# A change to a kernel

A Trainium2 kernel in Tile for eight cores. Each change is traced through the code before it is run; then its result is given, and at the end why.

## The inputs

From the reference program:

~~~python
D_MODEL = 1024
BATCH = 1
SEQ = 256
DEPTH = 1
HEAD_DIM = 64
N_HEADS_SB = 8
N_HEADS_MOBA = 8
D_SB = N_HEADS_SB * HEAD_DIM
D_MOBA = N_HEADS_MOBA * HEAD_DIM
SB_Q_BLOCK = 128
MOBA_BLOCK = 256
MOBA_TOPK = 3
MOBA_Q_CHUNK = 16
REL_BUCKETS = 32
REL_MAX_DIST = 128
N_EXPERTS = 32
TOP_K = 4
D_EXPERT = D_MODEL
SWIGLU_LIMIT = 7.0
SWIGLU_ALPHA = 1.702
RMS_EPS = 1e-6
IN_SPLIT_POINTS = (D_SB, 2 * D_SB, 3 * D_SB, 3 * D_SB + D_MOBA, 3 * D_SB + 2 * D_MOBA, 3 * D_SB + 3 * D_MOBA, 3 * D_SB + 3 * D_MOBA + D_MODEL)
D_IN_PROJ = 3 * D_SB + 3 * D_MOBA + 2 * D_MODEL
kernel_name = "hybrid_stickbreak_moba_moe_block"
_gather_blocks = jax.vmap(jax.vmap(lambda blk, idx: blk[idx]))
_drawn_inputs = setup_float32
def setup_float32(seed: int = 0) -> dict:
    key = jax.random.key(0)
    ks = jax.random.split(key, 15)
    f32 = jnp.float32
    nrm = lambda k, shape, s: jax.random.normal(k, shape, f32) * s
    return {
        "x": nrm(ks[0], (BATCH, SEQ, D_MODEL), 1.0),
        "norm_mix_g": 1.0 + nrm(ks[1], (DEPTH, D_MODEL), 0.02),
        "w_in": nrm(ks[2], (DEPTH, D_MODEL, D_IN_PROJ), D_MODEL ** -0.5),
        "w_proj_sb": nrm(ks[3], (DEPTH, D_SB, D_MODEL), D_SB ** -0.5),
        "w_proj_moba": nrm(ks[4], (DEPTH, D_MOBA, D_MODEL), D_MOBA ** -0.5),
        "w_out": nrm(ks[5], (DEPTH, D_MODEL, D_MODEL), D_MODEL ** -0.5),
        "rel_bias": nrm(ks[6], (REL_BUCKETS, N_HEADS_MOBA), 0.5),
        "norm_ffn_g": 1.0 + nrm(ks[7], (DEPTH, D_MODEL), 0.02),
        "w_router": nrm(ks[8], (DEPTH, D_MODEL, N_EXPERTS), D_MODEL ** -0.5),
        "b_router": nrm(ks[9], (DEPTH, N_EXPERTS), 0.01),
        "w_gate_up": nrm(ks[10], (DEPTH, N_EXPERTS, D_MODEL, 2 * D_EXPERT), D_MODEL ** -0.5),
        "b_gate_up": nrm(ks[11], (DEPTH, N_EXPERTS, 2 * D_EXPERT), 0.02),
        "w_down": nrm(ks[12], (DEPTH, N_EXPERTS, D_EXPERT, D_MODEL), D_EXPERT ** -0.5),
        "b_down": nrm(ks[13], (DEPTH, N_EXPERTS, D_MODEL), 0.02),
        "norm_final_g": 1.0 + nrm(ks[14], (D_MODEL,), 0.02),
    }
def setup_float32(seed=0):
    import zlib
    import numpy as np
    out = dict(_drawn_inputs(seed))
    spreads = {}
    factors = {'b_gate_up': 5.383, 'b_down': 6.134, 'norm_final_g': 2.876}
    for name, (base, spread) in spreads.items():
        noise = np.random.default_rng([zlib.crc32(name.encode()), seed]).standard_normal(out[name].shape)
        drawn = base * np.exp(spread * noise) if base else spread * noise
        out[name] = __import__('jax').numpy.asarray(drawn.astype(out[name].dtype))
    for name, factor in factors.items():
        out[name] = (out[name] * factor).astype(out[name].dtype)
    return out
def setup_inputs():
    return {k: jnp.asarray(v).astype(jnp.bfloat16) for k, v in setup_float32(0).items()}
~~~

## The kernel

This version passes the check below. Parts that the changes do not touch are left out, as marked.

~~~python
import math
import numpy as np
import ml_dtypes
import concourse.bass as bass
from concourse import mybir
# ... lines 6 to 11 stand in the diff
G8 = [list(range(8))]
C8 = ("core_a", "core_b", "hbm")
NEG = -1.0e30
NW = 32
CAP = 64
DEPTH = 3
HPT = BF
def input_shard_spec():
    return {
        "w_gate_up": (None, C8, None, None),
        "b_gate_up": (None, C8, None),
        "w_down": (None, C8, None, None),
        "b_down": (None, C8, None),
        "w_proj_sb": (None, None, C8),
        "w_proj_moba": (None, None, C8),
        "w_out": (None, C8, None),
        "rel_bias": (None, C8),
    }
def _buckets():
    n = np.arange(256)
    nf = np.maximum(n, 1).astype(np.float32)
    large = 16 + (np.log(nf / np.float32(16)) / np.float32(math.log(8)) * np.float32(16)).astype(np.int32)
    large = np.minimum(large, 31)
    return np.where(n < 16, n, large)
def _consts():
    i = np.arange(128)
    ident = np.eye(128, dtype=np.float32)
    ntri = -(i[:, None] >= i[None, :]).astype(np.float32)
    iota = np.broadcast_to(np.arange(1, CAP + 1, dtype=np.float32)[None, :], (128, CAP))
    flip = np.ascontiguousarray(ident[::-1])
    m = np.arange(32)
    rsum = np.concatenate([((i[:, None] % 16) * 2 + a == m[None, :]) for a in range(2)], axis=1).astype(np.float32)
    cb = np.concatenate([ident, ntri, flip, iota, rsum], axis=1).astype(ml_dtypes.bfloat16)
    oh = np.zeros((33, 384), np.float32)
    b = _buckets()
    for j in range(256):
# ... lines 48 to 53 stand in the diff
    cb_np, oh_np = _consts()
    cb_d = nc.inline_tensor(cb_np, name="cb_const")
    oh_d = nc.inline_tensor(oh_np, name="oh_const")
    pid = nc.partition_id()
    w_in = ins["w_in"]
    x = ins["x"]
    with tc.sbuf_pool(name="wpool", bufs=NW) as wpool, tc.sbuf_pool(name="main", bufs=1) as sb:
        xs = sb.tile([128, 2, 1024], BF, name="xs", tag="A4")
        wi = sb.tile([128, 8, 640], BF, name="wi", tag="D10")
        cb = sb.tile([128, 512], BF, name="cb")
        grm = sb.tile([8, 128], BF, name="grm")
        grf = sb.tile([8, 128], BF, name="grf")
        gm = sb.tile([128, 8], F32, name="gm")
        gf = sb.tile([128, 8], F32, name="gf")
        rb = sb.tile([33, 1], BF, name="rb")
        oh = sb.tile([33, 384], BF, name="oh")
        wv = w_in[0].rearrange("(k p) c -> p k c", p=128)
        def wi_load(eng, src, dst, n=64):
            eng.dma_start(out=wi[:, :, dst:dst + n], in_=wv[:, :, bass.ds(pid * n + src, n)])
        nc.vector.memset(rb[:], 1.0)
        nc.sync.dma_start(out=xs[:, 0, :], in_=x[0, 0:128, :])
        nc.scalar.dma_start(out=cb[:], in_=cb_d[:, :])
        nc.gpsimd.dma_start(out=grm[:], in_=ins["norm_mix_g"][0].rearrange("(k p) -> k p", p=128))
        nc.sync.dma_start(out=xs[:, 1, :], in_=x[0, 128:256, :])
        nc.gpsimd.dma_start(out=rb[0:32, :], in_=ins["rel_bias"][:, :])
# ... lines 79 to 82 left out
        wi_load(nc.sync, 2048, 192)
        wi_load(nc.sync, 1024, 256)
        wi_load(nc.sync, 2560, 320)
        wi_load(nc.sync, 3072, 384, 128)
        wi_load(nc.sync, 4096, 512, 128)
        ident = cb[:, 0:128]
        ntri = cb[:, 128:256]
        flip = cb[:, 256:384]
        iota = cb[:, 384:448]
        rsum = cb[:, 448:512].rearrange("p (a m) -> p a m", a=2)
        der = sb.tile([128, 4, 128], BF, name="der")
        nones, ones, zmask, tris = (der[:, n, :] for n in range(4))
        identf = sb.tile([128, 128], F32, name="identf")
        bo = sb.tile([128, 4, 32], F32, name="bo")
        bo1 = sb.tile([128, 32], F32, name="bo1")
        nc.vector.memset(nones, -1.0)
        nc.vector.memset(ones, 1.0)
        def derived():
            nc.gpsimd.tensor_scalar(out=zmask, in0=ntri, scalar1=-NEG, scalar2=None, op0=A.mult)
            nc.gpsimd.tensor_scalar(out=tris, in0=ntri, scalar1=1.0, scalar2=None, op0=A.add)
# ... lines 103 to 110 stand in the diff
        gnb = sb.tile([128, 256], BF, name="gnb")
        brb = sb.tile([32, 32], BF, name="brb")
        bgu = sb.tile([4, 2048], BF, name="bgu")
        bdn = sb.tile([4, 1024], BF, name="bdn")
        def late_loads():
            nc.sync.dma_start(out=wp[0:64], in_=ins["w_proj_sb"][0].rearrange("(r p) c -> p r c", p=64))
            nc.sync.dma_start(out=wp[64:128], in_=ins["w_proj_moba"][0].rearrange("(r p) c -> p r c", p=64))
            nc.sync.dma_start(out=wo[:], in_=ins["w_out"][0])
        def late_pool_loads():
            nc.gpsimd.dma_start(out=grf[:], in_=ins["norm_ffn_g"][0].rearrange("(k p) -> k p", p=128))
            nc.gpsimd.dma_start(out=wr[:], in_=ins["w_router"][0].rearrange("(k p) e -> p k e", p=128))
            nc.gpsimd.dma_start(out=xo[:], in_=x[0, bass.ds(pid * 32, 32)].rearrange("t (v f) -> v t f", v=4))
            nc.gpsimd.dma_start(out=gfb[:], in_=ins["norm_ffn_g"][0].rearrange("(v f) -> v f", v=4).unsqueeze(1).broadcast_to([4, 32, 256]))
            nc.gpsimd.dma_start(out=gnb[:], in_=ins["norm_final_g"][:].rearrange("(v f) -> v f", v=4).unsqueeze(1).broadcast_to([4, 32, 256]))
            nc.gpsimd.dma_start(out=brb[:], in_=ins["b_router"][0:1, :].broadcast_to([32, 32]))
            nc.gpsimd.dma_start(out=bgu[:], in_=ins["b_gate_up"][0])
            nc.gpsimd.dma_start(out=bdn[:], in_=ins["b_down"][0])
        wch = {}
        stream = []
        def wload(key, src, shape):
            t = wpool.tile(shape, BF, name="wt", tag="w")
            d = nc.sync.dma_start(out=t[:], in_=src)
            if len(stream) >= DEPTH:
                tc.add_manual_dep(d.ins, stream[-DEPTH].ins.name, mybir.DependencyInfo(mybir.DependencyClass.Sync, mybir.DependencyReason.DATA))
            stream.append(d)
            wch[key] = t
        def load_gu(e):
            gu = ins["w_gate_up"][0, e].rearrange("(k p) c -> p k c", p=128)
            for k in range(8):
                wload(("g", e, k), gu[:, k, :], [128, 2048])
        def load_dn(e):
            dn = ins["w_down"][0, e].rearrange("(k p) c -> p k c", p=128)
            if e == 3:
                for v in range(4):
                    wload(("d", e, v), dn[:, :, v * 256:(v + 1) * 256], [128, 8, 256])
                return
            for u in range(2):
                for f4 in range(2):
                    wload(("d", e, u, f4), dn[:, 4 * f4:4 * f4 + 4, u * 512:(u + 1) * 512], [128, 4, 512])
        late_loads()
        for e in ("g0", "g1", "d0", "g2", "d1"):
            (load_gu if e[0] == "g" else load_dn)(int(e[1]))
        tiny = sb.tile([1, 8], F32, name="tiny")
        nc.vector.memset(tiny[:], 0.0)
        nc.scalar.activation(tiny[:, 0:1], tiny[:, 1:2], AF.Softplus)
        onesf = sb.tile([128, 128], F32, name="onesf")
# ... lines 157 to 162 stand in the diff
        gall = sb.tile([128, 2, 32], F32, name="gall")
        with tc.psum_pool(name="psA", bufs=8) as ps, tc.collective(replica_groups=G8, shared_outs=[yall[:], hx[:], hall[:], gall[:]], sems=4) as cc:
            def pst(n, dt=F32, p=128):
                return ps.tile([p, n], dt, name="pt", tag="ps")
            xnT = sb.tile([128, 8, 256], BF, name="xnT", tag="C4")
            sq = sb.tile([128, 1024], BF, name="sq", tag="sq")
            ss = sb.tile([128, 2], F32, name="ss")
            rx = sb.tile([128, 2], F32, name="rx")
            for a in range(2):
                nc.scalar.activation(sq[:], xs[:, a, :], AF.Square, scale=1.0 / 32, accum_out=ss[:, a:a + 1])
            g_t = pst(8, BF)
            nc.tensor.transpose(g_t[:], grm[:], ident[0:8, 0:8])
            nc.vector.tensor_copy(gm[:], g_t[:])
            for a in range(2):
                for k4 in range(2):
                    tp = pst(512, BF)
                    for k in range(4):
                        nc.tensor.transpose(tp[:, k * 128:(k + 1) * 128], xs[:, a, (k4 * 4 + k) * 128:(k4 * 4 + k + 1) * 128], ident)
                    nc.vector.tensor_tensor(out=xnT[:, k4 * 4:k4 * 4 + 4, a * 128:(a + 1) * 128], in0=tp[:].rearrange("p (k t) -> p k t", k=4), in1=gm[:, k4 * 4:k4 * 4 + 4].unsqueeze(2).broadcast_to([128, 4, 128]), op=A.mult)
            nc.gpsimd.tensor_scalar(out=ss[:], in0=ss[:], scalar1=1e-6, scalar2=None, op0=A.add)
            powx = nc.gpsimd.tensor_tensor(out=rx[:], in0=ss[:], in1=mh[:], op=A.pow)
            dg = sb.tile([128, 256], F32, name="dg")
            for a in range(2):
                nc.vector.tensor_scalar(out=dg[:, a * 128:(a + 1) * 128], in0=ident, scalar1=rx[:, a:a + 1], scalar2=None, op0=A.mult)
            tb_ps = pst(512)
# ... lines 188 to 195 left out
            with tc.issue_after(tload.ins):
                late_pool_loads()
            q_ps, k_ps = pst(256), pst(256)
            v_ps = pst(256)
            for k in range(8):
                nc.tensor.matmul(q_ps[:], lhsT=wi[:, k, 0:128], rhs=xnT[:, k, :], start=k == 0, stop=k == 7)
            rb_ps = pst(256)
# ... lines 203 to 209 left out
            nc.vector.scalar_tensor_tensor(out=qT[:], in0=q_ps[:], scalar=0.125, in1=rB[:], op0=A.mult, op1=A.mult)
            nc.vector.tensor_tensor(out=kT[:], in0=k_ps[:], in1=rB[:], op=A.mult)
            z_ps = pst(512)
            blk = [(0, 0), (0, 1), (1, 1)]
            for i, (kb, qb) in enumerate(blk):
                o = z_ps[:, i * 128:(i + 1) * 128]
                diag = kb == qb
                nc.tensor.matmul(o, lhsT=kT[0:64, kb * 128:(kb + 1) * 128], rhs=qT[0:64, qb * 128:(qb + 1) * 128], start=i == 0, stop=not diag, skip_group_check=True)
                if diag:
                    nc.tensor.matmul(o, lhsT=ident, rhs=zmask, start=False, stop=True, skip_group_check=True)
            s_ps = pst(512)
            nc.tensor.matmul(s_ps[:, 0:128], lhsT=qT[64:128, 0:128], rhs=kT[64:128, 0:128], start=True, stop=False, skip_group_check=True)
            nc.tensor.matmul(s_ps[:, 128:384], lhsT=qT[64:128, 128:256], rhs=kT[64:128, :], start=False, stop=False, skip_group_check=True)
# ... lines 223 to 227 left out
            for a in range(2):
                vp = v_ps[:, a * 128:(a + 1) * 128]
                nc.vector.tensor_scalar(out=vt[:, a, :], in0=vp, scalar1=rx[:, a:a + 1], scalar2=None, op0=A.mult)
                nc.vector.scalar_tensor_tensor(out=vl[:, a, :], in0=vp, scalar=rx[:, a:a + 1], in1=vt[:, a, :], op0=A.mult, op1=A.subtract)
# ... lines 232 to 238 left out
            for s_, last in ((sp, False), (spl, True)):
                nc.tensor.matmul(z_ps[:, 0:128], lhsT=ntri, rhs=s_[:, 0:128], start=False, stop=last, skip_group_check=True)
                nc.tensor.matmul(z_ps[:, 128:256], lhsT=ntri, rhs=s_[:, 128:256], start=False, stop=False, skip_group_check=True)
                nc.tensor.matmul(z_ps[:, 128:256], lhsT=nones, rhs=s_[:, 256:384], start=False, stop=last, skip_group_check=True)
                nc.tensor.matmul(z_ps[:, 256:384], lhsT=ntri, rhs=s_[:, 256:384], start=False, stop=last, skip_group_check=True)
            nc.tensor.matmul(s_ps[:, 0:128], lhsT=flip, rhs=toep[:, 128:256], start=False, stop=True, skip_group_check=True)
            nc.tensor.matmul(s_ps[:, 128:384], lhsT=flip, rhs=toep[:], start=False, stop=True, skip_group_check=True)
# ... lines 246 to 249 left out
            for a, (lo, hi) in enumerate(rng):
                nc.vector.tensor_reduce(out=mx[:, a:a + 1], in_=s_ps[:, lo:hi], axis=AX.X, op=A.max, negate=True)
                nc.scalar.activation(pr[:, lo:hi], s_ps[:, lo:hi], AF.Exp, bias=mx[:, a:a + 1], accum_out=sm[:, a:a + 1])
            at = sb.tile([128, 384], BF, name="at")
# ... lines 254 to 258 left out
            for a, (lo, hi) in enumerate(rng):
                nc.vector.tensor_scalar(out=pr[:, lo:hi], in0=pr[:, lo:hi], scalar1=sm[:, a:a + 1], scalar2=None, op0=A.mult)
            pT_ps = pst(384, BF)
            for i in range(3):
                nc.tensor.transpose(pT_ps[:, i * 128:(i + 1) * 128], pr[:, i * 128:(i + 1) * 128], ident)
            pT = sb.tile([128, 384], BF, name="pT")
            nc.vector.tensor_copy(pT[:], pT_ps[:])
            y_ps = pst(256)
            y2_ps = pst(256)
            for n, (v_, a_) in enumerate(((vt, at), (vl, at), (vt, atl))):
                nc.tensor.matmul(y_ps[0:64, 0:256], lhsT=v_[:, 0, 0:64], rhs=a_[:, 0:256], start=n == 0, stop=n == 2, skip_group_check=True)
                nc.tensor.matmul(y_ps[0:64, 128:256], lhsT=v_[:, 1, 0:64], rhs=a_[:, 256:384], start=False, stop=n == 2, skip_group_check=True)
            for n, v_ in enumerate((vt, vl)):
                nc.tensor.matmul(y2_ps[64:128, 0:256], lhsT=v_[:, 0, 64:128], rhs=pT[:, 0:256], start=n == 0, stop=n == 1, skip_group_check=True)
                nc.tensor.matmul(y2_ps[64:128, 128:256], lhsT=v_[:, 1, 64:128], rhs=pT[:, 256:384], start=False, stop=n == 1, skip_group_check=True)
# ... lines 274 to 276 left out
            inc = cc.remote_dma_broadcast_einops(yall[:], yT[:], remote_sem=cc.sems[0], repeat="R p f -> S p R f")
            cc.wait_inc(cc.sems[0], inc, acquire=[yall[:]])
            g_ps = pst(512)
# ... lines 280 to 282 left out
            ge = sb.tile([128, 512], F32, name="ge", tag="E2")
            nc.vector.tensor_tensor(out=ge[:].rearrange("p (m t) -> p m t", m=2), in0=g_ps[:].rearrange("p (m t) -> p m t", m=2), in1=rB[:].unsqueeze(1).broadcast_to([128, 2, 256]), op=A.mult)
            nc.scalar.activation(ge[:], ge[:], AF.Tanh, scale=0.5)
            m_ps = pst(256)
            m2_ps = pst(256)
            for r in range(8):
                nc.tensor.matmul(m_ps[:], lhsT=wp[0:64, r, :], rhs=yall[0:64, r, :], start=r == 0, stop=r == 7)
                nc.tensor.matmul(m2_ps[:], lhsT=wp[64:128, r, :], rhs=yall[64:128, r, :], start=r == 0, stop=r == 7)
# ... lines 291 to 293 left out
            nc.vector.scalar_tensor_tensor(out=mg[:], in0=ge[:, 0:256], scalar=1.0, in1=m_ps[:], op0=A.add, op1=A.mult)
            nc.vector.scalar_tensor_tensor(out=mg2[:], in0=ge[:, 256:512], scalar=1.0, in1=m2_ps[:], op0=A.add, op1=A.mult)
            mL = sb.tile([128, 256], BF, name="mL")
            nc.vector.tensor_tensor(out=mg[:], in0=mg[:], in1=mg2[:], op=A.add)
            nc.scalar.copy(mT[:], mg[:])
            nc.vector.tensor_tensor(out=mL[:], in0=mg[:], in1=mT[:], op=A.subtract)
            hp = sb.tile([128, 4, 2, 256], HPT, name="hp", tag="C4")
            for hh in range(2):
                for a in range(2):
                    o_ps = pst(512)
                    nc.tensor.matmul(o_ps[:], lhsT=mT[:, a:a + 255:2], rhs=wo[:, hh * 512:(hh + 1) * 512], start=True, stop=False)
                    nc.tensor.matmul(o_ps[:], lhsT=mL[:, a:a + 255:2], rhs=wo[:, hh * 512:(hh + 1) * 512], start=False, stop=True)
# ... lines 306 to 309 left out
            inc = cc.remote_dma_broadcast_einops(hx[:], hp[:].rearrange("p v a f -> p (v a f)"), remote_sem=cc.sems[1], rearrange="R (S p) f -> S (R p) f", sizes={"p": 16})
            cc.wait_inc(cc.sems[1], inc, acquire=[hx[:]])
            hr_ps = pst(256)
            for v in range(4):
                for a in range(2):
                    nc.tensor.matmul(hr_ps[v * 32:(v + 1) * 32, :], lhsT=rsum[:, a, :], rhs=hx[:, v * 512 + a * 256:v * 512 + a * 256 + 256], start=a == 0, stop=a == 1, tile_position=(0, v * 32), skip_group_check=True)
            gf_t = pst(8, BF)
            nc.tensor.transpose(gf_t[:], grf[:], ident[0:8, 0:8])
            nc.vector.tensor_copy(gf[:], gf_t[:])
            wrf = sb.tile([128, 8, 32], F32, name="wrf")
            nc.gpsimd.tensor_tensor(out=wrf[:], in0=wr[:], in1=gf[:].unsqueeze(2).broadcast_to([128, 8, 32]), op=A.mult)
            h = sb.tile([128, 256], F32, name="h")
            nc.vector.scalar_tensor_tensor(out=h[:], in0=hr_ps[:], scalar=0.5, in1=xo[:], op0=A.mult, op1=A.add)
            ssh = sb.tile([128, 1], F32, name="ssh")
            nc.scalar.activation(sq[:, 0:256], h[:], AF.Square, accum_out=ssh[:])
            hT_ps = pst(256)
            for b in range(2):
                nc.tensor.transpose(hT_ps[:, b * 128:(b + 1) * 128], h[:, b * 128:(b + 1) * 128], identf[:])
            rh_ps = pst(1)
            nc.tensor.matmul(rh_ps[:], lhsT=bo[:].rearrange("p v t -> p (v t)"), rhs=ssh[:], start=True, stop=True)
            rh = sb.tile([128, 1], F32, name="rh")
            nc.vector.tensor_scalar(out=rh[:], in0=rh_ps[:], scalar1=1e-6, scalar2=None, op0=A.add)
            nc.gpsimd.tensor_tensor(out=rh[:], in0=rh[:], in1=mh[:, 0:1], op=A.pow)
            hn = sb.tile([128, 256], BF, name="hn")
            hT = sb.tile([128, 256], F32, name="hT")
            nc.vector.tensor_copy(hT[:], hT_ps[:])
            nc.vector.scalar_tensor_tensor(out=hn[:], in0=h[:], scalar=rh[:, 0:1], in1=gfb[:], op0=A.mult, op1=A.mult)
            inch = 0
            for v in range(4):
                inch += cc.remote_dma_broadcast_einops(hall[:, :, v * 256:(v + 1) * 256], hn[v * 32:(v + 1) * 32, :], remote_sem=cc.sems[2], repeat="R (p a) f -> S (R p) a f", sizes={"a": 2, "p": 16})
            l_ps = pst(32)
            for k in range(8):
                lo = k % 2 * 128 + k // 2 * 32
                nc.tensor.matmul(l_ps[0:32, :], lhsT=hT[:, lo:lo + 32], rhs=wrf[:, k, :], start=k == 0, stop=k == 7)
            lg = sb.tile([32, 32], F32, name="lg")
            nc.vector.scalar_tensor_tensor(out=lg[:], in0=l_ps[0:32, :], scalar=rh[0:32, 0:1], in1=brb[:], op0=A.mult, op1=A.add)
# ... lines 346 to 348 left out
            nc.vector.tensor_scalar(out=nm[:], in0=m8[:, 0:1], scalar1=-1.0, scalar2=None, op0=A.mult)
            el = sb.tile([32, 32], F32, name="el")
            nc.scalar.activation(el[:], lg[:], AF.Exp, bias=nm[:])
            sg = sb.tile([32, 1], F32, name="sg")
            eg = sb.tile([32, 32], F32, name="eg")
            nc.vector.scalar_tensor_tensor(out=eg[:], in0=lg[:], scalar=m8[:, 3:4], in1=el[:], op0=A.is_ge, op1=A.mult, accum_out=sg[:])
            nc.vector.reciprocal(sg[:], sg[:])
            gt = sb.tile([32, 32], F32, name="gt")
            nc.vector.tensor_scalar(out=gt[:], in0=eg[:], scalar1=sg[:], scalar2=None, op0=A.mult)
            inc = cc.remote_dma_broadcast_einops(gall[:], gt[:], remote_sem=cc.sems[3], repeat="R (p a) f -> S (R p) a f", sizes={"a": 2, "p": 16})
            cc.wait_inc(cc.sems[3], inc, acquire=[gall[:]])
            cc.wait_inc(cc.sems[2], inch, acquire=[hall[:]])
            gl = sb.tile([128, 2, 4], F32, name="gl")
            nc.vector.tensor_copy(gl[:], gall[:, :, bass.ds(pid * 4, 4)])
            mkb = sb.tile([128, 2, 4], BF, name="mkb")
            nc.vector.tensor_scalar(out=mkb[:], in0=gl[:], scalar1=0.0, scalar2=None, op0=A.is_gt)
            glb = sb.tile([128, 2, 4], BF, name="glb")
            nc.vector.tensor_copy(glb[:], gl[:])
            pos_ps = pst(8)
            nc.tensor.matmul(pos_ps[:, 0:8], lhsT=tris, rhs=mkb[:].rearrange("p a e -> p (a e)"), start=True, stop=False, skip_group_check=True)
# ... lines 369 to 374 stand in the diff
            hg = big[:, 0:2048].rearrange("p (k c) -> p k c", k=8)
            for k2 in range(4):
                gp = pst(512)
                for kk in range(2):
                    k = k2 * 2 + kk
                    for a in range(2):
                        nc.tensor.matmul(gp[:, kk * 256:(kk + 1) * 256], lhsT=hall[:, a, k * 128:(k + 1) * 128], rhs=P[:, a].rearrange("p e c -> p (e c)"), start=a == 0, stop=a == 1, skip_group_check=True)
                if k2 % 2 == 0:
# ... lines 383 to 393 stand in the diff
                for a in range(2):
                    pv = P2[:, a, e].rearrange("p d c -> p (d c)")
                    nc.tensor.transpose(pt_ps[:, a * 128:(a + 1) * 128], pv, ident)
                    nc.tensor.matmul(gs_ps[:, e:e + 1], lhsT=pv, rhs=glb[:, a, e:e + 1], start=a == 0, stop=a == 1, skip_group_check=True)
# ... lines 398 to 415 stand in the diff
                        nc.tensor.matmul(hp2[f // 8][:, f % 8, :], lhsT=wt[:, f * 128:(f + 1) * 128], rhs=hg[:, k, e * CAP:(e + 1) * CAP], start=False, stop=k == 7, skip_group_check=True)
                g5 = sb.tile([128, 8, CAP], F32, name="g5", tag="E2")
                uu = sb.tile([128, 8, CAP], F32, name="uu", tag="uu")
                th = sb.tile([128, 8, CAP], F32, name="th", tag="th")
                ac = sb.tile([128, 8, CAP], BF, name="ac", tag="ac", bufs=2)
                nc.vector.tensor_scalar(out=g5[:], in0=hp2[0][:], scalar1=7.0, scalar2=0.5, op0=A.min, op1=A.mult)
                nc.scalar.activation(th[:], g5[:], AF.Tanh, scale=1.702)
                nc.vector.tensor_scalar(out=uu[:], in0=hp2[1][:], scalar1=7.0, scalar2=-7.0, op0=A.min, op1=A.max)
                nc.vector.scalar_tensor_tensor(out=uu[:], in0=uu[:], scalar=1.0, in1=g5[:], op0=A.add, op1=A.mult)
                nc.vector.scalar_tensor_tensor(out=ac[:], in0=th[:], scalar=1.0, in1=uu[:], op0=A.add, op1=A.mult)
# ... lines 426 to 432 stand in the diff
                    lo = f % 2 * CAP
                    nc.tensor.matmul(y2[lo:lo + CAP, n[0]:n[1]], lhsT=acs[e][:, f, :], rhs=w(f), start=f == 1 and n[0] == 0, stop=f >= 6, skip_group_check=True)
            def down_half(e, u):
                y2 = y2_of(e, u)
                down(e, y2, lambda f: wch[("d", e, u, f // 4)][:, f % 4, :], (0, 512))
                if u == 0:
                    nc.vector.tensor_scalar(out=yb[e][:, 0:512], in0=y2[:], scalar1=gsl[:, e:e + 1], scalar2=None, op0=A.mult)
                else:
                    nc.scalar.mul(yb[e][:, 512:1024], y2[:], gsl[:, e:e + 1])
            ssf = sb.tile([128, 1], F32, name="ssf")
            accs = {}
            incs = {}
            def combine(c0, c1, e):
                u = c0 // 512
# ... lines 447 to 454 stand in the diff
                nc.scalar.copy(res[:, 256:512], accs[v // 2][1][:, v % 2 * 256:v % 2 * 256 + 256])
                incs[v] = cc.remote_dma_broadcast_einops(rx2[:, v, :], res, remote_sem=cc.sems[v], rearrange="R (S p) f -> S (R p) f", sizes={"p": 16})
            def receive(v):
                lo = v * 32
# ... lines 459 to 514 stand in the diff
~~~

## The check

Each version is built for the chip and then run in the instruction-level simulator with its race detector on. The run must end, and the outputs must be finite and agree with the reference within bounds. A version can fail by a data race, a semaphore race, a deadlock, NaN or inf, wrong values, a read of memory that it has not written, or a refusal by the build. The simulator fills memory that was never written with NaN and refuses most reads of bytes that still belong to an earlier tile. Tile gives a tile its slot at its first write; tiles of one tag take their slots in the order in which the code first writes them, while other ready work may be reordered; a deadlock over slots is found when the kernel is built.

## Change 1, to the kernel above

~~~diff
--- before.py
+++ after.py
@@ -6,6 +6,7 @@
 from concourse.kernels.custom_comms.mesh import tile_mesh_einops_device
 BF = mybir.dt.bfloat16
 F32 = mybir.dt.float32
+I32 = mybir.dt.int32
 A = mybir.AluOpType
 AF = mybir.ActivationFunctionType
 AX = mybir.AxisListType
@@ -48,6 +49,50 @@
         oh[b[255 - j], j] = 1.0
     oh[32, 256:] = NEG
     return cb, oh.astype(ml_dtypes.bfloat16)
+def overflow(tc, ps, sb, ins, big, hall, gov, bgu, bdn, sel, ident, ovt):
+    nc = tc.nc
+    hT = sb.tile([128, 8, 256], BF, name="o_hT", tag="B4")
+    for k in range(8):
+        t = ps.tile([128, 256], BF, name="o_t", tag="hpu", bufs=2)
+        for a in range(2):
+            nc.tensor.transpose(t[:, a * 128:(a + 1) * 128], hall[:, a, k * 128:(k + 1) * 128], ident)
+        nc.vector.tensor_copy(hT[:, k, :], t[:])
+    for e in range(4):
+        gu = ins["w_gate_up"][0, e].rearrange("(k p) (h c) -> p k h c", p=128, h=2)
+        dn = ins["w_down"][0, e]
+        rows = sel[:, e, :]
+        y = [ps.tile([128, 512], F32, name="o_y", tag=t) for t in ("acc0", "acc1", "y20", "y21")]
+        for a in range(2):
+            for u in range(2):
+                nc.tensor.matmul(y[2 * a + u][:], lhsT=rows, rhs=bdn[:, u * 512:(u + 1) * 512], start=True, stop=False, skip_group_check=True)
+        for f in range(8):
+            w = big[:, 2048:4096].rearrange("p (k g c) -> p k g c", k=8, g=2)
+            for g in range(2):
+                nc.scalar.dma_start(out=w[:, :, g, :], in_=gu[:, :, g, f * 128:(f + 1) * 128])
+            wd = big[:, 4096:5120]
+            nc.scalar.dma_start(out=wd, in_=dn[f * 128:(f + 1) * 128, :])
+            p = ps.tile([128, 2, 256], F32, name="o_p", tag="hpg", bufs=2)
+            for g in range(2):
+                lo = g * 1024 + f * 128
+                nc.tensor.matmul(p[:, g, :], lhsT=bgu[:, lo:lo + 128], rhs=rows.unsqueeze(1).broadcast_to([4, 2, 128]), start=g == 0, stop=False, skip_group_check=True)
+                for k in range(8):
+                    nc.tensor.matmul(p[:, g, :], lhsT=w[:, k, g, :], rhs=hT[:, k, :], start=False, stop=k == 7, skip_group_check=True)
+            g5 = sb.tile([128, 256], F32, name="o_g", tag="E2")
+            uu = sb.tile([128, 256], F32, name="o_u", tag="uu")
+            th = sb.tile([128, 256], F32, name="o_h", tag="th")
+            ac = sb.tile([128, 256], BF, name="o_a", tag="o_a")
+            nc.vector.tensor_scalar(out=g5[:], in0=p[:, 0, :], scalar1=7.0, scalar2=0.5, op0=A.min, op1=A.mult)
+            nc.scalar.activation(th[:], g5[:], AF.Tanh, scale=1.702)
+            nc.vector.tensor_scalar(out=uu[:], in0=p[:, 1, :], scalar1=7.0, scalar2=-7.0, op0=A.min, op1=A.max)
+            nc.vector.scalar_tensor_tensor(out=uu[:], in0=uu[:], scalar=1.0, in1=g5[:], op0=A.add, op1=A.mult)
+            nc.vector.scalar_tensor_tensor(out=ac[:], in0=th[:], scalar=1.0, in1=uu[:], op0=A.add, op1=A.mult)
+            for a in range(2):
+                for u in range(2):
+                    nc.tensor.matmul(y[2 * a + u][:], lhsT=ac[:, a * 128:(a + 1) * 128], rhs=wd[:, u * 512:(u + 1) * 512], start=False, stop=f == 7, skip_group_check=True)
+        for a in range(2):
+            for u in range(2):
+                o = ovt[:, a, u * 512:(u + 1) * 512]
+                nc.vector.scalar_tensor_tensor(out=o, in0=y[2 * a + u][:], scalar=gov[:, a, e:e + 1], in1=o, op0=A.mult, op1=A.add)
 def kernel(tc, ins, outs):
     nc = tc.nc
     out = outs[0]
@@ -103,8 +148,8 @@
             nc.gpsimd.tensor_copy(identf[:], ident)
             nc.vector.tensor_reduce(out=bo1[:], in_=ident.rearrange("p (v t) -> p t v", v=4), axis=AX.X, op=A.add)
             nc.vector.tensor_scalar(out=bo[:], in0=bo1[:].unsqueeze(1).broadcast_to([128, 4, 32]), scalar1=1.0 / 1024, scalar2=None, op0=A.mult)
-        wp = sb.tile([128, 8, 128], BF, name="wp")
-        wo = sb.tile([128, 1024], BF, name="wo")
+        wp = sb.tile([128, 8, 128], BF, name="wp", tag="wp2")
+        wo = sb.tile([128, 1024], BF, name="wo", tag="wo2")
         wr = sb.tile([128, 8, 32], BF, name="wr")
         xo = sb.tile([128, 256], BF, name="xo")
         gfb = sb.tile([128, 256], BF, name="gfb")
@@ -157,6 +202,8 @@
         nc.vector.memset(onesf[:], 1.0)
         mh = sb.tile([128, 2], F32, name="mh")
         nc.vector.memset(mh[:], -0.5)
+        ovt = sb.tile([128, 2, 1024], BF, name="ovt")
+        nc.gpsimd.memset(ovt[:], 0.0)
         yall = sb.tile([128, 8, 256], BF, name="yall", tag="B4")
         hx = sb.tile([128, 2048], BF, name="hx", tag="F4")
         hall = sb.tile([128, 2, 1024], BF, name="hall", tag="A4")
@@ -369,6 +416,15 @@
             nc.tensor.matmul(pos_ps[:, 4:8], lhsT=ones, rhs=mkb[:, 0, :], start=False, stop=True, skip_group_check=True)
             pm = sb.tile([128, 8], F32, name="pm")
             nc.vector.scalar_tensor_tensor(out=pm[:], in0=pos_ps[:], scalar=1.0, in1=mkb[:].rearrange("p a e -> p (a e)"), op0=A.add, op1=A.mult)
+            cnt_ps = pst(4)
+            for a in range(2):
+                nc.tensor.matmul(cnt_ps[:], lhsT=ones, rhs=mkb[:, a, :], start=a == 0, stop=a == 1)
+            cmax = sb.tile([1, 1], F32, name="cmax")
+            nc.vector.tensor_reduce(out=cmax[:], in_=cnt_ps[0:1, :], axis=AX.X, op=A.max)
+            cint = sb.tile([1, 1], I32, name="cint")
+            nc.vector.tensor_copy(cint[:], cmax[:])
+            gov = sb.tile([128, 2, 4], F32, name="gov")
+            nc.vector.scalar_tensor_tensor(out=gov[:].rearrange("p a e -> p (a e)"), in0=pm[:], scalar=float(CAP), in1=gl[:].rearrange("p a e -> p (a e)"), op0=A.is_gt, op1=A.mult)
             P = sb.tile([128, 2, 4, CAP], BF, name="P")
             nc.vector.tensor_tensor(out=P[:].rearrange("p a e c -> p (a e) c"), in0=iota.unsqueeze(1).broadcast_to([128, 8, CAP]), in1=pm[:].unsqueeze(2).broadcast_to([128, 8, CAP]), op=A.is_equal)
             big = sb.tile([128, 5120], BF, name="big", tag="D10")
@@ -383,11 +439,11 @@
                     nc.vector.tensor_copy(hg[:, k2 * 2:k2 * 2 + 2, :], gp[:].rearrange("p (k c) -> p k c", k=2))
                 else:
                     nc.scalar.copy(hg[:, k2 * 2:k2 * 2 + 2, :], gp[:].rearrange("p (k c) -> p k c", k=2))
-            sel = sb.tile([4, 4, CAP], BF, name="sel")
-            nc.vector.tensor_copy(sel[:], ident[0:4, 0:4].unsqueeze(2).broadcast_to([4, 4, CAP]))
-            PT = sb.tile([128, 4, 256], BF, name="PT")
+            sel = sb.tile([4, 4, 128], BF, name="sel")
+            nc.vector.tensor_copy(sel[:], ident[0:4, 0:4].unsqueeze(2).broadcast_to([4, 4, 128]))
+            PT = sb.tile([128, 4, 256], BF, name="PT", tag="wo2")
             gs_ps = pst(4)
-            P2 = sb.tile([128, 2, 4, 2, CAP], BF, name="P2")
+            P2 = sb.tile([128, 2, 4, 2, CAP], BF, name="P2", tag="wp2")
             nc.gpsimd.tensor_copy(P2[:].rearrange("p a e d c -> p (a e) d c"), P[:].rearrange("p a e c -> p (a e) c").unsqueeze(2).broadcast_to([128, 8, 2, CAP]))
             for e in range(4):
                 pt_ps = pst(256, BF)
@@ -398,18 +454,13 @@
                 nc.any.tensor_copy(PT[:, e, :], pt_ps[:])
             gsl = sb.tile([128, 4], F32, name="gsl")
             nc.vector.tensor_copy(gsl[:], gs_ps[:])
-        rx2 = sb.tile([128, 4, 512], BF, name="rx2", tag="B4")
-        fall = sb.tile([128, 4, 2, 256], BF, name="fall", tag="F4")
-        with tc.psum_pool(name="psB", bufs=1) as ps, tc.collective(replica_groups=G8, shared_outs=[rx2[:], fall[:]], sems=8) as cc:
-            yba = sb.tile([128, 2, 1024], BF, name="yba", tag="C4")
-            ybb = sb.tile([128, 2, 1024], BF, name="ybb", tag="A4")
-            yb = [yba[:, 0, :], yba[:, 1, :], ybb[:, 0, :], ybb[:, 1, :]]
+        with tc.psum_pool(name="psB", bufs=1) as ps:
             y2s = {}
             acs = {}
             def gate_up(e):
                 hp2 = [ps.tile([128, 8, CAP], F32, name="hps", tag=t, bufs=2) for t in ("hpg", "hpu")]
                 for f in range(16):
-                    nc.tensor.matmul(hp2[f // 8][:, f % 8, :], lhsT=bgu[:, f * 128:(f + 1) * 128], rhs=sel[:, e, :], start=f % 8 == 0, stop=False, skip_group_check=True)
+                    nc.tensor.matmul(hp2[f // 8][:, f % 8, :], lhsT=bgu[:, f * 128:(f + 1) * 128], rhs=sel[:, e, 0:CAP], start=f % 8 == 0, stop=False, skip_group_check=True)
                 for k in range(8):
                     wt = wch[("g", e, k)]
                     for f in range(16):
@@ -426,7 +477,7 @@
                 acs[e] = ac
             def y2_of(e, u):
                 y2 = ps.tile([128, 512], F32, name="y2", tag=f"y2{u}")
-                nc.tensor.matmul(y2[0:CAP, :], lhsT=sel[:, e, :], rhs=bdn[:, u * 512:(u + 1) * 512], start=True, stop=False, skip_group_check=True)
+                nc.tensor.matmul(y2[0:CAP, :], lhsT=sel[:, e, 0:CAP], rhs=bdn[:, u * 512:(u + 1) * 512], start=True, stop=False, skip_group_check=True)
                 return y2
             def down(e, y2, w, n):
                 for f in range(8):
@@ -447,8 +498,10 @@
                 if u not in accs:
                     tags = ("hpg", "hpu") if u else ("acc0", "acc1")
                     accs[u] = [ps.tile([128, 512], F32, name="acc", tag=t, bufs=2 if u else 1) for t in tags]
+                    for a in range(2):
+                        nc.tensor.matmul(accs[u][a][:], lhsT=ident, rhs=ovt[:, a, u * 512:(u + 1) * 512], start=True, stop=False, skip_group_check=True)
                 for a in range(2):
-                    nc.tensor.matmul(accs[u][a][:, c0 - u * 512:c1 - u * 512], lhsT=PT[:, e, a * 128:(a + 1) * 128], rhs=yb[e][:, c0:c1], start=e == 0, stop=e == 3, skip_group_check=True)
+                    nc.tensor.matmul(accs[u][a][:, c0 - u * 512:c1 - u * 512], lhsT=PT[:, e, a * 128:(a + 1) * 128], rhs=yb[e][:, c0:c1], start=False, stop=e == 3, skip_group_check=True)
             def send(v):
                 res = big[:, 2048 + v * 512:2560 + v * 512]
                 nc.vector.tensor_copy(res[:, 0:256], accs[v // 2][0][:, v % 2 * 256:v % 2 * 256 + 256])
@@ -459,56 +512,67 @@
                 cc.wait_inc(cc.sems[v], incs[v], acquire=[rx2[:, v, :]])
                 for a in range(2):
                     nc.tensor.matmul(rr[lo:lo + 32, :], lhsT=rsum[:, a, :], rhs=rx2[:, v, a * 256:(a + 1) * 256], start=False, stop=a == 1, tile_position=(0, lo), skip_group_check=True)
-                nc.scalar.activation(sq[lo:lo + 32, 0:256], rr[lo:lo + 32, :], AF.Square, accum_out=ssf[lo:lo + 32, :])
             with tc.manual_schedule(engines={mybir.EngineType.PE}):
                 gate_up(0)
-                gate_up(1)
-                down_half(0, 0)
-                down_half(0, 1)
-                combine(0, 512, 0)
-                load_gu(3)
-                gate_up(2)
-                down_half(1, 0)
-                down_half(1, 1)
-                combine(0, 512, 1)
-                load_dn(2)
-                load_dn(3)
-                gate_up(3)
-                combine(512, 1024, 0)
-                combine(512, 1024, 1)
-                down_half(2, 0)
-                down_half(2, 1)
-                combine(0, 512, 2)
-                rr = ps.tile([128, 256], F32, name="rr", tag="hpg", bufs=2)
-                nc.tensor.matmul(rr[:], lhsT=identf[:], rhs=h[:], start=True, stop=False, skip_group_check=True)
-                rf_ps = ps.tile([128, 1], F32, name="rf_ps", tag="hpu", bufs=2)
-                y3 = {}
+            E = mybir.EngineType
+            over = nc.values_load(cint[0:1, 0:1], engines=[E.PE, E.DVE, E.Activation, E.SP], min_val=0, max_val=256)
+            with tc.If(over > CAP):
+                overflow(tc, ps, sb, ins, big, hall, gov, bgu, bdn, sel, ident, ovt)
+            rx2 = sb.tile([128, 4, 512], BF, name="rx2", tag="B4")
+            fall = sb.tile([128, 4, 2, 256], BF, name="fall", tag="F4")
+            yba = sb.tile([128, 2, 1024], BF, name="yba", tag="C4")
+            ybb = sb.tile([128, 2, 1024], BF, name="ybb", tag="A4")
+            yb = [yba[:, 0, :], yba[:, 1, :], ybb[:, 0, :], ybb[:, 1, :]]
+            with tc.collective(replica_groups=G8, shared_outs=[rx2[:], fall[:]], sems=8) as cc:
+                with tc.manual_schedule(engines={mybir.EngineType.PE}):
+                    gate_up(1)
+                    down_half(0, 0)
+                    down_half(0, 1)
+                    combine(0, 512, 0)
+                    load_gu(3)
+                    gate_up(2)
+                    down_half(1, 0)
+                    down_half(1, 1)
+                    combine(0, 512, 1)
+                    load_dn(2)
+                    load_dn(3)
+                    gate_up(3)
+                    combine(512, 1024, 0)
+                    combine(512, 1024, 1)
+                    down_half(2, 0)
+                    down_half(2, 1)
+                    combine(0, 512, 2)
+                    rr = ps.tile([128, 256], F32, name="rr", tag="hpg", bufs=2)
+                    nc.tensor.matmul(rr[:], lhsT=identf[:], rhs=h[:], start=True, stop=False, skip_group_check=True)
+                    rf_ps = ps.tile([128, 1], F32, name="rf_ps", tag="hpu", bufs=2)
+                    y3 = {}
+                    for v in range(4):
+                        u, c = v // 2, v % 2 * 256
+                        if c == 0:
+                            y3[u] = y2_of(3, u)
+                        down(3, y3[u], lambda f: wch[("d", 3, v)][:, f, :], (c, c + 256))
+                        if v % 2:
+                            nc.vector.tensor_scalar(out=yb[3][:, v * 256:v * 256 + 256], in0=y3[u][:, c:c + 256], scalar1=gsl[:, 3:4], scalar2=None, op0=A.mult)
+                        else:
+                            nc.scalar.mul(yb[3][:, v * 256:v * 256 + 256], y3[u][:, c:c + 256], gsl[:, 3:4])
+                        if v == 0:
+                            combine(512, 1024, 2)
+                        else:
+                            combine(v * 256 - 256, v * 256, 3)
+                            send(v - 1)
+                    combine(768, 1024, 3)
+                    send(3)
+                    for v in range(4):
+                        receive(v)
+                    nc.scalar.activation(sq[:, 0:256], rr[:], AF.Square, accum_out=ssf[:])
+                    nc.tensor.matmul(rf_ps[:], lhsT=bo[:].rearrange("p v t -> p (v t)"), rhs=ssf[:], start=True, stop=True)
+                rf = sb.tile([128, 1], F32, name="rf")
+                nc.vector.tensor_scalar(out=rf[:], in0=rf_ps[:], scalar1=1e-6, scalar2=None, op0=A.add)
+                nc.gpsimd.tensor_tensor(out=rf[:], in0=rf[:], in1=mh[:, 0:1], op=A.pow)
+                fo = sb.tile([128, 256], BF, name="fo")
+                nc.vector.scalar_tensor_tensor(out=fo[:], in0=rr[:], scalar=rf[:], in1=gnb[:], op0=A.mult, op1=A.mult)
+                incf = [cc.remote_dma_broadcast_einops(fall[:, v], fo[v * 32:(v + 1) * 32, :], remote_sem=cc.sems[4 + v], repeat="R (p a) f -> S (R p) a f", sizes={"a": 2, "p": 16}) for v in range(4)]
+                ov = out[0].rearrange("(p a) (v f) -> v p a f", a=2, v=4)
                 for v in range(4):
-                    u, c = v // 2, v % 2 * 256
-                    if c == 0:
-                        y3[u] = y2_of(3, u)
-                    down(3, y3[u], lambda f: wch[("d", 3, v)][:, f, :], (c, c + 256))
-                    if v % 2:
-                        nc.vector.tensor_scalar(out=yb[3][:, v * 256:v * 256 + 256], in0=y3[u][:, c:c + 256], scalar1=gsl[:, 3:4], scalar2=None, op0=A.mult)
-                    else:
-                        nc.scalar.mul(yb[3][:, v * 256:v * 256 + 256], y3[u][:, c:c + 256], gsl[:, 3:4])
-                    if v == 0:
-                        combine(512, 1024, 2)
-                    else:
-                        combine(v * 256 - 256, v * 256, 3)
-                        send(v - 1)
-                combine(768, 1024, 3)
-                send(3)
-                for v in range(4):
-                    receive(v)
-                nc.tensor.matmul(rf_ps[:], lhsT=bo[:].rearrange("p v t -> p (v t)"), rhs=ssf[:], start=True, stop=True)
-            rf = sb.tile([128, 1], F32, name="rf")
-            nc.vector.tensor_scalar(out=rf[:], in0=rf_ps[:], scalar1=1e-6, scalar2=None, op0=A.add)
-            nc.gpsimd.tensor_tensor(out=rf[:], in0=rf[:], in1=mh[:, 0:1], op=A.pow)
-            fo = sb.tile([128, 256], BF, name="fo")
-            nc.vector.scalar_tensor_tensor(out=fo[:], in0=rr[:], scalar=rf[:], in1=gnb[:], op0=A.mult, op1=A.mult)
-            incf = [cc.remote_dma_broadcast_einops(fall[:, v], fo[v * 32:(v + 1) * 32, :], remote_sem=cc.sems[4 + v], repeat="R (p a) f -> S (R p) a f", sizes={"a": 2, "p": 16}) for v in range(4)]
-            ov = out[0].rearrange("(p a) (v f) -> v p a f", a=2, v=4)
-            for v in range(4):
-                cc.wait_inc(cc.sems[4 + v], incf[v], acquire=[fall[:, v]])
-                (nc.sync if v % 2 else nc.scalar).dma_start(out=ov[v], in_=fall[:, v])
+                    cc.wait_inc(cc.sems[4 + v], incf[v], acquire=[fall[:, v]])
+                    (nc.sync if v % 2 else nc.scalar).dma_start(out=ov[v], in_=fall[:, v])
~~~

### Trace

1. The hunks in order.
   - `I32` is added.
   - `overflow` is added. It uses SBUF tags B4, E2, uu, th and o_a, `big[:, 2048:5120]`, and PSUM tags hpu, hpg, acc0, acc1, y20 and y21.
   - `wp` and `wo` get tags wp2 and wo2.
   - `ovt` [128,2,1024] BF is added and cleared on Pool.
   - `cnt_ps`, `cmax`, `cint` and `gov` are added.
   - `sel` widens to 128 columns. `PT` takes wo2 and `P2` takes wp2.
   - `rx2`, `fall`, `yba`, `ybb` and the second collective move below `gate_up(0)` and a `tc.If`.
   - `gate_up` and `y2_of` slice `sel[:, e, 0:CAP]`.
   - `combine` opens each accumulator with `ident` times `ovt`, and its own matmuls become `start=False`.
   - `receive` loses its Square, and one Square over 128 partitions follows the four receives.

2. Does `ovt` get written before it is read? `nc.gpsimd.memset(ovt[:], 0.0)` covers all 2×1024 columns. The If body may add to it. The first reader after the If is `rhs=ovt[:, a, u * 512:(u + 1) * 512]` in `combine`. Every byte has a writer whether or not the branch runs. Closed.

3. Shared tags.
   - `wp` is 8×128×2 = 2048 B, and `P2` is 2·4·2·64·2 = 2048 B. The last reads of `wp` are the `m_ps`/`m2_ps` matmuls. `P2` is first written after routing, which depends on their results through `mg`, `hp`, `hx` and `h`.
   - `wo` is 2048 B, and `PT` is 4·256·2 = 2048 B. The last read of `wo` is the `o_ps` loop, before `hp`. `PT` is first written by `nc.any.tensor_copy(PT[:, e, :], pt_ps[:])`.
   - In both tags the earlier tile is first written by `late_loads()`, so the order of first writes agrees with the code. No cycle arises.

4. Space. `ovt` adds 4096 B, and the two shared tags remove 2048 + 2048 B. `sel` grows from 512 to 1024 B, `o_a` adds 512 B, and three small tiles take 32 B each, so net growth is 1120 B per partition. `wpool` takes 32×4096 = 131072 B. Some tiles of `main` are declared in lines left out, so the total cannot be formed. The growth is small; a residual doubt stays.

5. The count. `mkb` is 0/1, `ones` is all 1, and `cnt_ps[:, e]` sums `mkb[:, 0, e]` and `mkb[:, 1, e]` over 128 partitions with `start=a == 0, stop=a == 1`. Each column is the exact count in fp32, at most 256. `cmax` is [1,1] from PSUM partition 0, a legal single-PSUM-input VectorE read. `cint` converts to int32. The range `min_val=0, max_val=256` fits. `cnt_ps` is one more tile in the 8-slot tag ps; its two matmuls need only `mkb`, and its one reader is `cmax`, so its slot frees without a later tile.

6. `gov`: `pm > 64` times `gl`, all [128,8] views in SBUF. `pm` is the one-based position for chosen tokens and 0 otherwise. `P` matches `iota` 1..64, so positions 65 and above go to `gov` and none is counted twice.

7. Is the branch taken? Four choices over 32 experts and 256 tokens give a mean of 32 per expert, and `CAP` is 64. The earlier version dropped positions above 64 and passes the check. This strongly suggests that no expert exceeds 64, or that dropped tokens do not matter. The body must still build, and would have to be right if taken.

8. Body shapes.
   - `o_t` [128,256] BF takes bf16 transposes, the same dtype as `hall`.
   - `y` holds four banks, acc0, acc1, y20 and y21. hpg and hpu have two slots each, 4 + 4 = 8 banks.
   - The bias uses `rows` [4,128] and `bdn` [4,512] into [128,512].
   - `w` is 8·2·128 = 2048 columns at 2048:4096, and `wd` is 1024 at 4096:5120; `big` ends at 5120.
   - The gate bias streams `rows.unsqueeze(1).broadcast_to([4, 2, 128])`, 256 elements, into `p[:, g, :]` with 256 columns. The rhs is 3-D and the output 2-D. The element counts agree, and a zero step is an ordinary later-dim step. Whether the builder compares ranks is not printed.

9. PSUM flags in the body. For g = 0 `start=True` clears the bank. For g = 1 the bias has `start=False`, so its columns have clear bits and are overwritten, as the Trainium skill's PSUM page states for disjoint columns of one bank. Each `y` bank starts once, with a full 512-column write. The sums are sound.

10. Could the body deadlock? For f = 0 ACT issues three DMAs, PE fills `p`, ACT does Tanh, DVE makes `ac`, and PE adds to `y`. For f = 1 the DMAs wait for f = 0's reads of `w` and `wd`. Those of `wd` need f = 0's Tanh, which stands earlier on ACT; those of `w` only fill `p` and do not need it. f = 7 is alike. For e = 1 the `y` slots wait for e = 0's four DVE updates, which need only f = 7's stop matmuls. No cycle.

11. Engines of the If. The body uses PE, DVE and ACT, with its DMAs on `nc.scalar`. `over` is loaded on PE, DVE, Activation and SP, so each body engine has the value. Pool has no instruction in the body. Does the condition read `cint` before its write? `cint` is a tracked tile written by `tensor_copy`, and the load names `cint[0:1, 0:1]`; Tile generates the wait from such an access. Semaphores of an untaken block are Tile's work.

12. Tiles living across the If. `hall` (A4) is read in the body; `ybb` (A4) is now first written after it. `o_hT` takes B4 after `yall`, and `rx2` follows. `ac` of expert 0 sits in a separate two-slot tag from `o_a`. E2, uu and th are last read by `ac`'s inputs in `gate_up(0)`. `hg` is in `big[:, 0:2048]`, untouched by the body. `send` writes 2048:4096 later and is tracked against the body's `w`.

13. Weight stream. The preloads are g0 8, g1 8, d0 4, g2 8 and d1 4, which is 32 = NW. None waits for a slot, so SP reaches its register load. `load_gu(3)` comes after the If and takes slots freed by `gate_up(0)`, which finishes independently of the If. No cycle through SP.

14. Second collective. Its body starts after the If, and `shared_outs` names `rx2` and `fall`, created just before. `fall` takes F4 after `hx`, whose readers ended with `hr_ps`. Semaphores 0..3 serve `send`/`receive` and 4..7 serve `incf`, with the same increments and waits as before. Each core takes its own branch, so a slower peer only delays. Nothing in the If sends.

15. `combine`. For u = 0 the first call is `combine(0, 512, 0)`: two ident matmuls clear and write the full banks acc0 and acc1 with zeros, then expert 0 adds 512 columns. For u = 1 the first call is `combine(512, 1024, 0)` after `gate_up(3)`, taking hpg and hpu slots; later `rr` and `rf_ps` take the others in the same order as before. The last calls are 256 wide with `stop=e == 3`. The sums equal the old ones plus zero.

16. The single Square. Four `receive` calls fill `rr` on partitions 0–31, 32–63, 64–95 and 96–127, after an fp32 ident seed of all 128. `nc.scalar.activation(sq[:, 0:256], rr[:], AF.Square, accum_out=ssf[:])` reads all of it and writes all 128 `ssf` values before the `rf_ps` matmul. The ACT read of this bank no longer falls between PE writes to it; a tracked dependency orders it last. Correct.

17. Weighing. No printed line gives a race, an unwritten read or a wrong sum. What remains is build risk: the near-full SBUF (step 4), the 3-D rhs (step 8) and Tile's handling of a large If. The riskiest new access is the `ovt` seed after a possibly untaken block, closed by the full Pool memset. The forecast is a pass, with refusal by the build as the main alternative.

Verdict before the run: it passes the check (chance of passing: 70 in 100).

### Result

The version passed the check.

## Why change 1 passed

A near version deadlocked:

~~~text
concourse.bass_interp.DeadlockException: Deadlock detected!
Tile o_hT_790 (needed by I-789, BassTileConditionalBlock from kernel.py::524) is waiting for a slot of tag 'B4' of pool 'main' (bufs=1); all of that tag's slots are held by rx2_608.
Tile wt_2371 (needed by I-2372, InstDMACopy from kernel.py::177) is waiting for a slot of tag 'w' of pool 'wpool' (bufs=32); all of that tag's slots are held by wt_165, wt_167, wt_169, wt_171, wt_173, wt_175, wt_177, wt_179, wt_181, wt_183, wt_185, wt_187, wt_189, wt_191, wt_193, wt_195, wt_197, wt_199, wt_201, wt_203, wt_205, wt_207, wt_209, wt_211, wt_2176, wt_2178, wt_2180, wt_2182, wt_2184, wt_2186, wt_2188, wt_2190.
[cut]
~~~

From that version to this one (the hunks that bear on the fault; 2 others are left out):

~~~diff
--- before.py
+++ after.py
@@ -455,10 +455,5 @@
             gsl = sb.tile([128, 4], F32, name="gsl")
             nc.vector.tensor_copy(gsl[:], gs_ps[:])
-        rx2 = sb.tile([128, 4, 512], BF, name="rx2", tag="B4")
-        fall = sb.tile([128, 4, 2, 256], BF, name="fall", tag="F4")
-        with tc.psum_pool(name="psB", bufs=1) as ps, tc.collective(replica_groups=G8, shared_outs=[rx2[:], fall[:]], sems=8) as cc:
-            yba = sb.tile([128, 2, 1024], BF, name="yba", tag="C4")
-            ybb = sb.tile([128, 2, 1024], BF, name="ybb", tag="A4")
-            yb = [yba[:, 0, :], yba[:, 1, :], ybb[:, 0, :], ybb[:, 1, :]]
+        with tc.psum_pool(name="psB", bufs=1) as ps:
             y2s = {}
             acs = {}
@@ -522,56 +517,62 @@
             E = mybir.EngineType
             over = nc.values_load(cint[0:1, 0:1], engines=[E.PE, E.DVE, E.Activation, E.SP], min_val=0, max_val=256)
-            with tc.If(over > 30):
+            with tc.If(over > CAP):
                 overflow(tc, ps, sb, ins, big, hall, gov, bgu, bdn, sel, ident, ovt)
-            with tc.manual_schedule(engines={mybir.EngineType.PE}):
-                gate_up(1)
-                down_half(0, 0)
-                down_half(0, 1)
-                combine(0, 512, 0)
-                load_gu(3)
-                gate_up(2)
-                down_half(1, 0)
-                down_half(1, 1)
-                combine(0, 512, 1)
-                load_dn(2)
-                load_dn(3)
-                gate_up(3)
-                combine(512, 1024, 0)
-                combine(512, 1024, 1)
-                down_half(2, 0)
-                down_half(2, 1)
-                combine(0, 512, 2)
-                rr = ps.tile([128, 256], F32, name="rr", tag="hpg", bufs=2)
-                nc.tensor.matmul(rr[:], lhsT=identf[:], rhs=h[:], start=True, stop=False, skip_group_check=True)
-                rf_ps = ps.tile([128, 1], F32, name="rf_ps", tag="hpu", bufs=2)
-                y3 = {}
+            rx2 = sb.tile([128, 4, 512], BF, name="rx2", tag="B4")
+            fall = sb.tile([128, 4, 2, 256], BF, name="fall", tag="F4")
+            yba = sb.tile([128, 2, 1024], BF, name="yba", tag="C4")
+            ybb = sb.tile([128, 2, 1024], BF, name="ybb", tag="A4")
+            yb = [yba[:, 0, :], yba[:, 1, :], ybb[:, 0, :], ybb[:, 1, :]]
+            with tc.collective(replica_groups=G8, shared_outs=[rx2[:], fall[:]], sems=8) as cc:
+                with tc.manual_schedule(engines={mybir.EngineType.PE}):
+                    gate_up(1)
+                    down_half(0, 0)
+                    down_half(0, 1)
+                    combine(0, 512, 0)
+                    load_gu(3)
+                    gate_up(2)
+                    down_half(1, 0)
+                    down_half(1, 1)
+                    combine(0, 512, 1)
+                    load_dn(2)
+                    load_dn(3)
+                    gate_up(3)
+                    combine(512, 1024, 0)
+                    combine(512, 1024, 1)
+                    down_half(2, 0)
+                    down_half(2, 1)
+                    combine(0, 512, 2)
+                    rr = ps.tile([128, 256], F32, name="rr", tag="hpg", bufs=2)
+                    nc.tensor.matmul(rr[:], lhsT=identf[:], rhs=h[:], start=True, stop=False, skip_group_check=True)
+                    rf_ps = ps.tile([128, 1], F32, name="rf_ps", tag="hpu", bufs=2)
+                    y3 = {}
+                    for v in range(4):
+                        u, c = v // 2, v % 2 * 256
+                        if c == 0:
+                            y3[u] = y2_of(3, u)
+                        down(3, y3[u], lambda f: wch[("d", 3, v)][:, f, :], (c, c + 256))
+                        if v % 2:
+                            nc.vector.tensor_scalar(out=yb[3][:, v * 256:v * 256 + 256], in0=y3[u][:, c:c + 256], scalar1=gsl[:, 3:4], scalar2=None, op0=A.mult)
+                        else:
+                            nc.scalar.mul(yb[3][:, v * 256:v * 256 + 256], y3[u][:, c:c + 256], gsl[:, 3:4])
+                        if v == 0:
+                            combine(512, 1024, 2)
+                        else:
+                            combine(v * 256 - 256, v * 256, 3)
+                            send(v - 1)
+                    combine(768, 1024, 3)
+                    send(3)
+                    for v in range(4):
+                        receive(v)
+                    nc.scalar.activation(sq[:, 0:256], rr[:], AF.Square, accum_out=ssf[:])
+                    nc.tensor.matmul(rf_ps[:], lhsT=bo[:].rearrange("p v t -> p (v t)"), rhs=ssf[:], start=True, stop=True)
+                rf = sb.tile([128, 1], F32, name="rf")
+                nc.vector.tensor_scalar(out=rf[:], in0=rf_ps[:], scalar1=1e-6, scalar2=None, op0=A.add)
+                nc.gpsimd.tensor_tensor(out=rf[:], in0=rf[:], in1=mh[:, 0:1], op=A.pow)
+                fo = sb.tile([128, 256], BF, name="fo")
+                nc.vector.scalar_tensor_tensor(out=fo[:], in0=rr[:], scalar=rf[:], in1=gnb[:], op0=A.mult, op1=A.mult)
+                incf = [cc.remote_dma_broadcast_einops(fall[:, v], fo[v * 32:(v + 1) * 32, :], remote_sem=cc.sems[4 + v], repeat="R (p a) f -> S (R p) a f", sizes={"a": 2, "p": 16}) for v in range(4)]
+                ov = out[0].rearrange("(p a) (v f) -> v p a f", a=2, v=4)
                 for v in range(4):
-                    u, c = v // 2, v % 2 * 256
-                    if c == 0:
-                        y3[u] = y2_of(3, u)
-                    down(3, y3[u], lambda f: wch[("d", 3, v)][:, f, :], (c, c + 256))
-                    if v % 2:
-                        nc.vector.tensor_scalar(out=yb[3][:, v * 256:v * 256 + 256], in0=y3[u][:, c:c + 256], scalar1=gsl[:, 3:4], scalar2=None, op0=A.mult)
-                    else:
-                        nc.scalar.mul(yb[3][:, v * 256:v * 256 + 256], y3[u][:, c:c + 256], gsl[:, 3:4])
-                    if v == 0:
-                        combine(512, 1024, 2)
-                    else:
-                        combine(v * 256 - 256, v * 256, 3)
-                        send(v - 1)
-                combine(768, 1024, 3)
-                send(3)
-                for v in range(4):
-                    receive(v)
-                nc.scalar.activation(sq[:, 0:256], rr[:], AF.Square, accum_out=ssf[:])
-                nc.tensor.matmul(rf_ps[:], lhsT=bo[:].rearrange("p v t -> p (v t)"), rhs=ssf[:], start=True, stop=True)
-            rf = sb.tile([128, 1], F32, name="rf")
-            nc.vector.tensor_scalar(out=rf[:], in0=rf_ps[:], scalar1=1e-6, scalar2=None, op0=A.add)
-            nc.gpsimd.tensor_tensor(out=rf[:], in0=rf[:], in1=mh[:, 0:1], op=A.pow)
-            fo = sb.tile([128, 256], BF, name="fo")
-            nc.vector.scalar_tensor_tensor(out=fo[:], in0=rr[:], scalar=rf[:], in1=gnb[:], op0=A.mult, op1=A.mult)
-            incf = [cc.remote_dma_broadcast_einops(fall[:, v], fo[v * 32:(v + 1) * 32, :], remote_sem=cc.sems[4 + v], repeat="R (p a) f -> S (R p) a f", sizes={"a": 2, "p": 16}) for v in range(4)]
-            ov = out[0].rearrange("(p a) (v f) -> v p a f", a=2, v=4)
-            for v in range(4):
-                cc.wait_inc(cc.sems[4 + v], incf[v], acquire=[fall[:, v]])
-                (nc.sync if v % 2 else nc.scalar).dma_start(out=ov[v], in_=fall[:, v])
+                    cc.wait_inc(cc.sems[4 + v], incf[v], acquire=[fall[:, v]])
+                    (nc.sync if v % 2 else nc.scalar).dma_start(out=ov[v], in_=fall[:, v])
~~~

The place most easily broken is the slot of tag `B4` (one slot in pool `main`), which `yall`, `o_hT` inside the If, and `rx2` use in turn. The rule, which follows from what the check says of Tile and is borne out by the message: a tag's tiles must get their slot in an order that lets each earlier holder finish.

In the passing version `rx2 = sb.tile([128, 4, 512], BF, name="rx2", tag="B4")` and the `tc.collective(... shared_outs=[rx2[:], fall[:]] ...)` that names it stand after `overflow(...)`, so `o_hT` takes and frees the slot before `rx2`.

In the near version both stand before `gate_up(0)`. The message says `o_hT_790`, needed by the `BassTileConditionalBlock`, waits for `B4`, held by `rx2_608`. The uses of `rx2` in `send` and `receive` depend on the If through `ovt`, which its body writes and `combine` reads, so it cannot be released first. Likely opening the collective counts as the first touch of `rx2`; the message names the holder, not the line.

The `wt_2371` line is likely a consequence: weight slots are not freed while work behind the If stands still. The threshold also differs (30 against `CAP`, which is 64), but an If is scheduled whether or not it is taken, so the threshold does not explain a build-time deadlock.

On a chip. No chip run of this version is shown, and a pass in the simulator leaves that open.

The trace in hindsight. Steps 12 and 14 decided it: "`o_hT` takes B4 after `yall`, and `rx2` follows" and `shared_outs` naming tiles "created just before". They state the right order, though not that the collective's opening could claim the slot too early.

Step 15 is false as a general statement: its "with zeros" and "the old ones plus zero" hold only where the If is not taken. Where it is taken, `ovt` carries the overflow sums into the accumulators, as the change intends. Step 4's 1120 B recounts: 4096 − 4096 + 512 + 512 + 96.

Step 7 inferred that the branch is not taken or that dropped tokens do not matter; no printed run shows which. Steps 4, 8 and 11 left space, rank and If handling partly open; the passed check settles these for this version, except the run of whichever side of the If was not taken. Step 4 also rested on left-out lines.

To carry over. When a conditional body takes a tile from a single-slot tag, check that a later tile of that tag, and any collective that lists it in `shared_outs`, is opened only after the block.
